# A change to a kernel

A Trainium2 kernel in Tile. Each change is traced through the code before it is run; then its result is given, and at the end why.

## The inputs

From the reference program:

~~~python
D_MODEL = 1024
BATCH = 1
SEQ = 256
DEPTH = 2
BLOCK = 128
HEAD_DIM = 64
N_HEADS_FOX = 16
N_HEADS_DIL = 16
WIDTH_FOX = N_HEADS_FOX * HEAD_DIM
WIDTH_DIL = N_HEADS_DIL * HEAD_DIM
DIL_PATTERNS = ((128, 1), (512, 4), (2048, 16))
N_HEADS_RET = 4
RET_QK_DIM = 256
RET_V_DIM = 512
RET_CHUNK = 128
ROT_BASE = 10000.0
EPS = 1e-6
NEG = -1e30
N_EVEN = (DEPTH + 1) // 2
N_ODD = DEPTH // 2
EVEN_IN = 4 * WIDTH_FOX + N_HEADS_FOX + 4 * WIDTH_DIL
EVEN_MIX = WIDTH_FOX + WIDTH_DIL
ODD_IN = 2 * N_HEADS_RET * RET_QK_DIM + 2 * N_HEADS_RET * RET_V_DIM
ODD_MIX = N_HEADS_RET * RET_V_DIM
f32 = jnp.float32
N_HEADS = 8
N_KV = 2
HPG = N_HEADS // N_KV
ATTN_W = N_HEADS * HEAD_DIM
KV_W = N_KV * HEAD_DIM
CONV_CH = D_MODEL - ATTN_W
CONV_W = 3
D_MIX = ATTN_W + CONV_CH
CMP_BLOCK = 32
CMP_STRIDE = 16
CMP_HIDDEN = 256
SEL_BLOCK = 64
SEL_TOPN = 16
WINDOW = 512
WIN_QBLOCK = 128
SEL_QCHUNK = 64
D_FF = 2816
N_EXPERTS = 8
TOP_K = 2
D_FF_EXPERT = 1408
N_DENSE = (DEPTH + 1) // 2
def setup_inputs(seed=0):
    out = dict(first_inputs(seed))
    for name, value in second_inputs(seed + 1).items():
        if name != "x":
            out[name + "_2"] = value
    return out
def setup_inputs(seed=0):
    import zlib
    import numpy as np
    out = dict(_drawn_inputs(seed))
    spreads = {}
    factors = {'even_norm': 4.29, 'cmp_pos_2': 4.638, 'cmp_b1_2': 8.0, 'cmp_b2_2': 8.0, 'odd_norm': 8.0}
    for name, (base, spread) in spreads.items():
        noise = np.random.default_rng([zlib.crc32(name.encode()), seed]).standard_normal(out[name].shape)
        drawn = base * np.exp(spread * noise) if base else spread * noise
        out[name] = jnp.asarray(drawn.astype(out[name].dtype))
    for name, factor in factors.items():
        out[name] = (out[name] * factor).astype(out[name].dtype)
    return out
~~~

## The kernel

This version passes the check below. Parts that the changes do not touch are left out, as marked.

~~~python
# ... lines 1 to 5 stand in the diff
from concourse import mybir
F32 = mybir.dt.float32
F32R = mybir.dt.float32r
BF = mybir.dt.bfloat16
I32 = mybir.dt.int32
AF = mybir.ActivationFunctionType
ALU = mybir.AluOpType
AX = mybir.AxisListType.X
S, D = 256, 1024
NEG = -1e30
# ... lines 16 to 27 stand in the diff
            t = self.raw_p.tile([128, 2048], F32, name="w_raw")
            self.nc.sync.dma_start(t[:, :ap.shape[1]], ap)
            self.raw[self.loaded] = (t, ap.shape[1])
            self.loaded += 1
    def split(self, upto):
        while self.split_to < min(upto, len(self.src)):
            self.load(self.split_to + 1)
            t, w = self.raw.pop(self.split_to)
            hi = self.hi_p.tile([128, 2048], F32R, name="w_hi")
            lo = self.lo_p.tile([128, 2048], F32R, name="w_lo")
            n = 2048 // self.pieces
# ... lines 39 to 52 stand in the diff
class Side:
    def __init__(self):
        self.queue, self.active = [], []
        self.every, self.count, self.ticks, self.delay = 1, 0, 0, 1
    def add(self, gen):
        self.queue.append([gen, self.ticks + self.delay])
    def run(self, it):
        it[1] += 1
        it[2] = next(it[0], "end")
# ... lines 62 to 67 left out
    def pump(self):
        self.count += 1
        if self.count % self.every == 0:
            self.advance()
    def advance(self):
# ... lines 73 to 76 left out
        if self.queue and self.ticks > self.queue[0][1] and (not self.active or self.active[-1][1] >= 3):
            self.active.append([self.queue.pop(0)[0], 0, None])
            self.run(self.active[-1])
    def drain(self):
        while self.queue or self.active:
            self.pre()
            self.advance()
class Stack:
    def __init__(self, nc, tc, ctx, a, out, order, dbg=None):
        self.nc, self.tc, self.a, self.out, self.dbg = nc, tc, a, out, dbg or {}
        self.const = ctx.enter_context(tc.tile_pool(name="const", bufs=1))
        self.wpools = [ctx.enter_context(tc.tile_pool(name=n, bufs=b))
# ... lines 89 to 95 stand in the diff
        self.pend = []
    def bank(self, shape):
        return self.ps.tile(shape, F32, name="ps")
    def small(self, w, name, dt=F32):
        return self.sm.tile([128, w], dt, name=name)
    def spare(self):
        return self.wpools[0].tile([128, 2048], F32, name="w_raw")[:].rearrange("p (t d) -> p t d", t=2)
    def rows(self, *aps, queue=None):
        t = self.spare()
        for i, ap in enumerate(aps):
            (queue or self.nc.gpsimd).dma_start(t[:, i, :], bass.AP(tensor=ap.tensor, offset=ap.offset,
                                                                  ap=[[0, 128], [1, D]]))
        return [t[:, i, :] for i in range(len(aps))]
    def mm3(self, out, l, r, start, stop):
        t = self.nc.tensor
        t.matmul(out, l[0], r[0], start=start, stop=False, skip_group_check=True)
        t.matmul(out, l[0], r[1], start=False, stop=False, skip_group_check=True)
        t.matmul(out, l[1], r[0], start=False, stop=stop, skip_group_check=True)
    def evac(self):
        self.side.pre()
        for f in self.pend:
            f()
        self.pend = []
    def feature_unit(self, done, chunks=2):
        self.evac()
        w = [t[:, :1024 * chunks].rearrange("p (k c) -> p k c", k=8) for t in self.W.next()]
        ps = self.bank([128, 2, S])
        for c in range(chunks):
            for k in range(8):
                self.mm3(ps[:, c, :], [t[:, k, c * 128:(c + 1) * 128] for t in w],
# ... lines 126 to 167 stand in the diff
        x, y, t = self.small(1, "rs_x"), self.small(1, "rs_y"), self.small(1, "rs_t")
        v.tensor_scalar(x[:], var, 0.5 * mul, 0.5 * eps, op0=ALU.mult, op1=ALU.add)
        yi = y[:].bitcast(I32)
        v.tensor_single_scalar(yi, x[:].bitcast(I32), 1, op=ALU.logical_shift_right)
        v.tensor_scalar(yi, yi, -1, 0x5f3759df - (1 << 22) - (1 << 31), op0=ALU.mult, op1=ALU.add)
        for _ in range(3):
            v.scalar_tensor_tensor(t[:], y[:], y[:], x[:], op0=ALU.mult, op1=ALU.mult)
            v.scalar_tensor_tensor(y[:], t[:], 1.5, y[:], op0=ALU.subtract, op1=ALU.mult)
# ... lines 176 to 178 left out
    def add_to_x(self, tt, acc, factor):
        for n, d in enumerate(self.halves()):
            xs = self.x[:, tt, d]
            if factor == 1.0:
                self.nc.vector.tensor_add(xs, xs, acc[n][:])
            else:
                self.nc.vector.scalar_tensor_tensor(xs, xs, factor, acc[n][:], op0=ALU.mult, op1=ALU.add)
    def rms(self, tt, g, out):
        xs = self.x[:, tt, :]
        ss = self.small(1, "ss")
        self.nc.scalar.activation(out, xs, AF.Square, accum_out=ss[:])
# ... lines 190 to 196 stand in the diff
        st = self.sm.tile([128, 2, 6], F32, name="ln_st")
        for n, d in enumerate(self.halves()):
            if acc is not None:
                v.scalar_tensor_tensor(xs[:, d], xs[:, d], ALPHA, acc[n][:], op0=ALU.mult, op1=ALU.add)
            if rms is not None:
                v.tensor_mul(xs[:, d], xs[:, d], rms[0][:, d])
            v.bn_stats(st[:, n, :], xs[:, d])
        mv = self.small(2, "ln_mv")
        v.bn_aggr(mv[:], st[:])
        if rms is None:
            r = self.rsqrt(mv[:, 1:2], 1.0, 1e-5)
        else:
            v.scalar_tensor_tensor(mv[:, 1:2], rms[1], 1e-5, mv[:, 1:2], op0=ALU.mult, op1=ALU.add)
# ... lines 210 to 230 stand in the diff
    def scores(self, q, kz, extra):
        S1, S0 = self.bank([128, 2, 256]), self.bank([128, 2, 128])
        for i, (a, b) in enumerate(((0, 0), (0, 1), (1, 0))):
            self.nc.tensor.matmul(S1[:], q[a][:, 128:256], kz[b][:], start=i == 0, stop=False, skip_group_check=True)
        extra(S1, S0, 1)
        for i, (a, b) in enumerate(((0, 0), (0, 1), (1, 0))):
            self.nc.tensor.matmul(S0[:], q[a][:, 0:128], kz[b][:, :, 0:128], start=i == 0, stop=False,
                                  skip_group_check=True)
# ... lines 239 to 244 left out
    def softmax(self, P, S1, S0, gate=None):
# ... lines 246 to 251 left out
        for p, src, o in ((P1, S1, 0), (P0, S0, 2)):
            for h in range(2):
                s.activation(p[:, h, :], src[:, h, :], AF.Exp, bias=mx[:, o + h:o + h + 1],
# ... lines 255 to 259 left out
        for h in range(2):
            v.tensor_scalar(P1[:, h, :], P1[:, h, :], rs[:, h:h + 1], None, op0=ALU.mult)
            s.activation(P0[:, h, :], P0[:, h, :], AF.Copy, scale=rs[:, 2 + h:3 + h])
        return P1, P0
    def transpose_p(self, P, P1, P0):
        T1, T0 = self.bank([128, 2, 2, 128]), self.bank([128, 2, 128])
# ... lines 266 to 280 left out
    def setup(self, dm):
        nc, a, c = self.nc, self.a, self.const
        self.x = c.tile([128, 2, D], F32, name="x")
        self.xs = self.spare()
        cst = c.tile([128, 328], F32, name="cst")
        g, = self.rows(a["even_norm"], queue=nc.scalar)
        for tt in range(2):
# ... lines 288 to 290 left out
        self.W.load(RAW - 2)
# ... lines 292 to 295 left out
        self.xT = [c.tile([128, 8, S], F32R, name=f"xT{i}") for i in range(2)]
        for tt in range(2):
            self.rms(tt, g, self.xs[:, tt, :])
        nc.vector.tensor_copy(self.identr[:], self.ident)
        nc.vector.tensor_copy(self.cm[:], cst[:, 128:256])
    def even(self):
        nc, a, tc = self.nc, self.a, self.tc
        with ExitStack() as ctx:
# ... lines 304 to 323 left out
            self.split_into(dm[0][:], dm[1][:], dmf[:])
            def fa_done(ps):
                z, ab, u, l = (self.xs[0:16, 0, S * i:S * i + S] for i in range(4))
                v = nc.vector
                v.tensor_scalar(z, ps[0:16, 0, :], bf[:], None, op0=ALU.add)
                v.scalar_tensor_tensor(ab, z, -1.0, z, op0=ALU.mult, op1=ALU.min)
                nc.scalar.activation(ab, ab, AF.Exp)
                v.tensor_scalar(u, ab, 1.0, None, op0=ALU.add)
                nc.scalar.activation(l, u, AF.Ln)
                v.tensor_scalar(u, u, -1.0, None, op0=ALU.add)
                v.tensor_sub(ab, ab, u)
                v.tensor_scalar(u, u, 1.0, None, op0=ALU.add)
# ... lines 336 to 338 left out
                v.scalar_tensor_tensor(l, z, 0.0, l, op0=ALU.min, op1=ALU.subtract)
                v.memset(u, 1.0)
                v.tensor_tensor_scan(z, u, l, 0.0, op0=ALU.mult, op1=ALU.subtract)
                self.split_into(cc[0][:], cc[1][:], z)
# ... lines 343 to 362 left out
            pairs, vs, gs = {}, {}, {}
            self.side.every = 2
            def qk_done(i, ps):
                q = [io.tile([128, S], F32R, name=f"q{j}") for j in range(2)]
                self.split_into(q[0][:], q[1][:], ps[:, 0, :], 0.125)
                kz = kzs[i % 2]
                for g in range(2):
                    r = slice(64 * g, 64 * g + 64)
                    self.split_into(kz[0][r, g, :], kz[1][r, g, :], ps[r, 1, :])
                pairs[i] = (q, kz)
            def v_done(i, ps):
                t = io.tile([128, 2, S], F32, name="v")
                nc.scalar.activation(t[:], ps[:], AF.Copy)
                vs[i] = t
            def g_done(i, ps):
                th = io.tile([128, 2, S], F32, name="th", bufs=1)
                nc.scalar.activation(th[:], ps[:], AF.Tanh, scale=0.5)
                t = io.tile([128, 2, S], F32, name="g")
                nc.vector.scalar_tensor_tensor(t[:], th[:], 1.0, ps[:], op0=ALU.add, op1=ALU.mult)
                gs[i] = t
            def attend(i, ch):
                q, kz = pairs.pop(i)
# ... lines 385 to 388 left out
                PT = self.transpose_p(P, P1, P0)
                yield
                o = self.o.tile([128, S], F32, name="o")
                vt = vs[ch // 2][:].rearrange("p t (c h d) -> p t c h d", c=2, h=2)[:, :, ch % 2]
                self.pv(o, PT, vt[:, 0], vt[:, 1], True, True)
                yt = P.tile([128, S], F32, name="y", bufs=1)
                nc.vector.scalar_tensor_tensor(yt[:], o[:], 0.5, gs[ch // 2][:, ch % 2, :], op0=ALU.mult, op1=ALU.mult)
                self.split_into(y[0][:, ch, :], y[1][:, ch, :], yt[:])
# ... lines 397 to 403 stand in the diff
                    for e in range(2):
# ... lines 405 to 417 stand in the diff
        nc, a, tc, v = self.nc, self.a, self.tc, self.nc.vector
        with ExitStack() as ctx:
            self.sm = ctx.enter_context(tc.tile_pool(name="sm", bufs=4))
            big = ctx.enter_context(tc.tile_pool(name="l1", bufs=1))
            y = [big.tile([128, 16, S], F32R, name=f"y{i}") for i in range(2)]
            cs = big.tile([128, 2, S], F32, name="cs")
            nc.gpsimd.dma_start(cs[:], a["cossin"])
            dec = big.tile([128, 4, S], F32, name="dec")
# ... lines 426 to 428 left out
            def rot_done(key, ps):
# ... lines 430 to 435 left out
                self.split_into(p[0][:], p[1][:], r[:])
                qk[key] = p
            def v_done(c, ps):
                if c == 0:
                    vs[0] = [io.tile([128, 2, 512], F32R, name=f"v{j}") for j in range(2)]
                d = slice(256 * c, 256 * c + 256)
                self.split_into(vs[0][0][:, :, d], vs[0][1][:, :, d], ps[:])
            def g_done(h, c, ps):
                if c == 0:
                    gs[h] = io.tile([128, 2, 512], F32, name="gs", bufs=2)
                th = io.tile([128, 2, S], F32, name="rt")
                nc.scalar.activation(th[:], ps[:], AF.Tanh, scale=0.5)
                v.scalar_tensor_tensor(gs[h][:, :, 256 * c:256 * c + 256], th[:], 1.0, ps[:], op0=ALU.add, op1=ALU.mult)
                if c == 1:
                    ready.add(h)
            def retain(h, q, k, vv):
                st = self.bank([128, 2, S])
                for sb in range(2):
                    for j in range(2):
                        l = [t[:, j, sb * 128:(sb + 1) * 128] for t in k]
                        self.mm3(st[:, sb, :], l, [t[:, j, :] for t in q], j == 0, j == 1)
# ... lines 457 to 462 left out
                self.split_into(Ap[0][:], Ap[1][:], A[:])
                yield
                o = [self.bank([128, 512]) for _ in range(2)]
                for tt, b, sb, first, last in ((0, 0, 0, True, True), (1, 1, 0, True, False), (1, 2, 1, False, True)):
                    self.mm3(o[tt][:], [t[:, b, :] for t in Ap], [t[:, sb, :] for t in vv], first, last)
                yield
                yn = io.tile([128, 2, 512], F32, name="yn")
                for tt in range(2):
# ... lines 471 to 474 left out
                    v.scalar_tensor_tensor(mr[:], mv[:, 0:1], -1.0, r[:], op0=ALU.mult, op1=ALU.mult)
                    nc.scalar.activation(yn[:, tt, :], o[tt][:], AF.Identity, bias=mr[:], scale=r[:])
                while h not in ready:
                    yield
                for tt in range(2):
                    v.scalar_tensor_tensor(yn[:, tt, :], yn[:, tt, :], 0.5, gs[h][:, tt, :], op0=ALU.mult, op1=ALU.mult)
                    ps = self.bank([128, 4, 128])
                    for c in range(4):
                        nc.tensor.transpose(ps[:, c, :], yn[:, tt, c * 128:(c + 1) * 128], self.ident)
                    d = slice(tt * 128, (tt + 1) * 128)
# ... lines 485 to 503 stand in the diff
                ms = self.small(1, "ms")
# ... lines 505 to 512 stand in the diff
        with ExitStack() as ctx:
            self.sm = ctx.enter_context(tc.tile_pool(name="sm", bufs=4))
            big = ctx.enter_context(tc.tile_pool(name="mx", bufs=1))
            cv = ctx.enter_context(tc.tile_pool(name="conv", bufs=1))
            P = ctx.enter_context(tc.tile_pool(name="mxp", bufs=2))
            two = lambda n, sh, dt=F32R, pool=None: [(pool or big).tile(sh, dt, name=f"{n}{j}") for j in range(2)]
            yc, q = two("yc", [128, 4, S]), two("q", [128, 4, S])
            osum = big.tile([128, 4, S], F32, name="osum")
# ... lines 521 to 531 left out
            def q_done(j, ps):
                self.split_into(q[0][:, 2 * j:2 * j + 2, :], q[1][:, 2 * j:2 * j + 2, :], ps[:], 0.125)
            def k_done(ps):
                for i, n in enumerate(("s", "w")):
                    for g in range(2):
                        r = slice(64 * g, 64 * g + 64)
                        self.split_into(kz[n][0][r, g, :], kz[n][1][r, g, :], ps[r, i, :])
            def v_done(ps):
                s.activation(vv[:], ps[:], AF.Copy)
            def gates_done(ps):
                th = cv.tile([32, S], F32, name="t")
                s.activation(th[:], ps[0:32, 0, :], AF.Tanh, scale=0.5)
                pt = self.bank([128, 2, 32])
                for tt in range(2):
                    nc.tensor.transpose(pt[:, tt, :], th[:, tt * 128:(tt + 1) * 128], self.ident[0:32, 0:32])
                v.tensor_scalar(gt[:], pt[:], 0.5, 0.5, op0=ALU.mult, op1=ALU.add)
# ... lines 548 to 571 left out
            def bg_done(j, ps):
                for i in range(2):
# ... lines 574 to 576 left out
                    v.tensor_scalar(t[:], z[:, 2:S + 2], wc[:, c, 2:3], None, op0=ALU.mult)
                    v.scalar_tensor_tensor(t[:], z[:, 1:S + 1], wc[:, c, 1:2], t[:], op0=ALU.mult, op1=ALU.add)
                    v.scalar_tensor_tensor(t[:], z[:, 0:S], wc[:, c, 0:1], t[:], op0=ALU.mult, op1=ALU.add)
                    v.tensor_mul(t[:], t[:], ps[:, i, :])
                    self.split_into(yc[0][:, c, :], yc[1][:, c, :], t[:])
            with tc.tile_pool(name="cmp", bufs=1) as cp:
                win = [two(f"win{c}", [128, 578], pool=cp) for c in range(2)]
                Z = two("Z", [128, 640], pool=cp)
# ... lines 585 to 600 left out
                def c_done(ps):
                    for c in range(2):
                        wb = cp.tile([128, 2, 16, 8], F32, name="wb")
                        wf = cp.tile([128, 16, 2, 15], F32, name="wf")
                        for g in range(2):
                            for par in range(2):
                                src = ps[64 * g:64 * g + 64, c, par::2].rearrange("p (m b) -> p m b", b=8)
                                dst = wb[64 * par:64 * par + 64, g]
                                if par:
                                    s.activation(dst, src, AF.Copy)
                                else:
                                    v.tensor_copy(dst, src)
# ... lines 613 to 617 left out
                        self.split_into(win[c][0][:, 0:480], win[c][1][:, 0:480],
                                        wf[:].rearrange("p j g n -> p (j g n)"))
                hid = [cp.tile([32, 2, 256], F32, name=f"hid{j}") for j in range(2)]
                def hidden(c):
                    hp = self.bank([128, 256])
                    for h in range(2):
                        self.evac()
                        w = [t[:].rearrange("p (k c) -> p k c", k=8) for t in self.W.next()]
                        for k in range(8):
                            j = 30 * (8 * h + k)
                            self.mm3(hp[:], [t[:, j:j + 128] for t in win[c]], [t[:, k, :] for t in w],
# ... lines 629 to 631 left out
                def gelu():
                    x, u = (h[:] for h in hid)
                    v.tensor_mul(u, x, x)
                    v.tensor_scalar(u, u, 0.044715, 1.0, op0=ALU.mult, op1=ALU.add)
                    v.tensor_mul(u, u, x)
                    s.activation(u, u, AF.Tanh, scale=0.7978845608028654)
                    v.scalar_tensor_tensor(u, u, 1.0, x, op0=ALU.add, op1=ALU.mult)
                    ps = self.bank([128, 2, 2, 32])
# ... lines 640 to 643 left out
                    s.activation(hT[:], ps[:], AF.Copy, scale=0.5)
                def compressed():
                    kp = self.bank([128, 15])
# ... lines 647 to 651 left out
                    v.tensor_scalar(kf[:], kp[:], b2k[:], None, op0=ALU.add)
                    for g in range(2):
                        r = slice(64 * g, 64 * g + 64)
                        hi, lo = (t[r, 64 * g:64 * g + 576].rearrange("p (a b) -> p a b", b=144)[:, :, 0:15] for t in Z)
                        src = kf[r, None, :].to_broadcast([64, 4, 15])
                        s.activation(hi, src, AF.Copy)
                        v.tensor_sub(lo, src, hi.bitcast(F32))
# ... lines 659 to 664 left out
                    vp = self.bank([128, 64])
# ... lines 666 to 673 left out
                def cmp_scores():
                    ps = self.bank([128, S])
                    for p in range(4):
                        self.mm3(ps[:], [t[:, 128 * p:128 * p + 128] for t in Z], [t[:, p, :] for t in q], p == 0, p == 3)
                    sc = cp.tile([128, S], F32, name="sc")
                    s.activation(sc[:], ps[:], AF.Copy)
                    pt = self.bank([128, 2, 8, 16])
# ... lines 681 to 691 left out
                    v.reduce_sum(sm[:], e[:], axis=AX)
                    v.reciprocal(sm[:], sm[:])
                    v.tensor_mul(sm[:], sm[:], gt[:, :, 0:8])
                    for tt in range(2):
                        v.tensor_mul(e[:, tt], e[:, tt], sm[:, tt, :, None].to_broadcast([128, 8, 16]))
                        v.tensor_mul(e[:, tt], e[:, tt], self.cmm[:, tt, None, :].to_broadcast([128, 8, 16]))
                    pb = self.bank([128, S])
                    for tt in range(2):
# ... lines 700 to 706 stand in the diff
                self.feature_unit(gates_done, 1)
                self.side.every = 2
                for p in range(4):
                    for kind in ("s", "w"):
                        self.side.add(attend(p, kind))
                self.feature_unit(c_done)
                for c in range(2):
                    hidden(c)
                gelu()
                for j in range(2):
                    for c in (2 * j, 2 * j + 1):
                        self.feature_unit(lambda ps, c=c: uc_done(c, ps))
# ... lines 719 to 725 stand in the diff
            self.side.drain()
            for p in range(4):
                o = self.o.tile([128, S], F32, name="o")
# ... lines 729 to 735 stand in the diff
        with ExitStack() as ctx:
            self.sm = ctx.enter_context(tc.tile_pool(name="sm", bufs=4))
            big = ctx.enter_context(tc.tile_pool(name="ff", bufs=1))
            io = ctx.enter_context(tc.tile_pool(name="ffio", bufs=2))
            h = [big.tile([128, 22, S], F32R, name=f"h{i}") for i in range(2)]
            def up_done(j, ps):
                th = io.tile([128, S], F32, name="th")
                nc.scalar.activation(th[:], ps[:, 0, :], AF.Tanh, scale=0.5)
                v.scalar_tensor_tensor(th[:], th[:], 1.0, ps[:, 0, :], op0=ALU.add, op1=ALU.mult)
                v.scalar_tensor_tensor(th[:], th[:], 0.5, ps[:, 1, :], op0=ALU.mult, op1=ALU.mult)
                self.split_into(h[0][:, j, :], h[1][:, j, :], th[:])
            def up_tokens(j, ps):
                th = io.tile([128, 2, 128], F32, name="th")
                pt = self.bank([128, S])
                nc.scalar.activation(th[:], ps[:, :, 0:128], AF.Tanh, scale=0.5)
                v.scalar_tensor_tensor(th[:], th[:], 1.0, ps[:, :, 0:128], op0=ALU.add, op1=ALU.mult)
                v.scalar_tensor_tensor(th[:], th[:], 0.5, ps[:, :, 128:256], op0=ALU.mult, op1=ALU.mult)
# ... lines 753 to 767 stand in the diff
        with ExitStack() as ctx:
            self.sm = ctx.enter_context(tc.tile_pool(name="sm", bufs=4))
            big = ctx.enter_context(tc.tile_pool(name="moe", bufs=1))
            io = ctx.enter_context(tc.tile_pool(name="moeio", bufs=2))
            big_ = lambda n, sh, dt=F32: big.tile([128] + sh, dt, name=n)
            iota, before, lower = big_("iota", [S]), big_("before", [2, 128], BF), big_("lower", [8, 8])
            nc.gpsimd.dma_start(iota[:], a["iota"])
            nc.gpsimd.dma_start(lower[:], a["lower"])
# ... lines 776 to 779 left out
            def route(ps):
# ... lines 781 to 783 left out
                pt = self.bank([128, 2, 32])
# ... lines 785 to 808 left out
                pp = self.bank([128, 3, 8])
# ... lines 810 to 815 left out
                v.scalar_tensor_tensor(slot[:], pp[:, 0:2, :], 1.0, sel[:], op0=ALU.add, op1=ALU.mult)
                v.tensor_scalar(slot[:], slot[:], -1.0, None, op0=ALU.add)
                v.reduce_max(mx[:, 0:1], pp[:, 2, :], axis=AX)
                v.tensor_copy(most[:], mx[:, 0:1])
            self.feature_unit(route, 1)
            self.evac()
            hp = [t[:].rearrange("p k s -> p (k s)").rearrange("p (t d) -> p t d", t=2) for t in self.xT]
            self.split_into(hp[0], hp[1], self.x[:])
            nc.gpsimd.tensor_scalar(self.x[:], self.x[:], ALPHA, None, op0=ALU.mult)
            xe = {}
            def gather(e, base):
# ... lines 827 to 832 left out
                xt = [[io.tile([128, 8, 128], F32R, name=f"xe{j}", bufs=3) for j in range(2)] for _ in range(2)]
                for k in range(0, 8, 2):
                    ps = self.bank([128, 2, 2, 128])
# ... lines 836 to 841 left out
                    for i in range(2):
                        self.split_into(xt[i][0][:, k:k + 2], xt[i][1][:, k:k + 2], ps[:, :, i])
                    yield
                DT, gs = io.tile([128, 2, 2, 128], F32R, name="DT"), self.small(2, "gs")
                pt, pg = self.bank([128, 2, 2, 128]), self.bank([128, 2])
# ... lines 847 to 856 left out
            def up(W, e):
                x, _, _ = xe[e]
                he = hes[e] = io.tile([128, 11, 128], F32, name="he")
                for j in range(0, 11, 2):
                    n = min(2, 11 - j)
                    ps = self.bank([128, 2, 2, 128])
                    for i in range(n):
                        w = [t[:].rearrange("p (k c) -> p k c", k=8) for t in W.next()]
                        for k in range(8):
                            self.mm3(ps[:, i], [t[:, k, :] for t in x], [t[:, k, :] for t in w], k == 0, k == 7)
                        self.side.pump()
                    th = io.tile([128, 2, 128], F32, name="th")
                    s.activation(th[:, :n], ps[:, :n, 0, :], AF.Tanh, scale=0.5)
                    v.scalar_tensor_tensor(th[:, :n], th[:, :n], 1.0, ps[:, :n, 0, :], op0=ALU.add, op1=ALU.mult)
                    v.scalar_tensor_tensor(he[:, j:j + n], th[:, :n], 0.5, ps[:, :n, 1, :], op0=ALU.mult, op1=ALU.mult)
                    yield
            def down(W, e):
                he = hes.pop(e)
                hT = [io.tile([128, 11, 128], F32R, name=f"hT{j}", bufs=1) for j in range(2)]
                for c in range(0, 11, 4):
                    n = min(4, 11 - c)
                    ps = self.bank([128, 4, 128])
                    for i in range(n):
                        nc.tensor.transpose(ps[:, i, :], he[:, c + i, :], self.ident)
                    self.split_into(hT[0][:, c:c + n], hT[1][:, c:c + n], ps[:, :n])
                acc = [self.bank([128, 512]) for _ in range(2)]
                for c in range(0, 11, 2):
                    n = min(2, 11 - c)
                    w = [t[:, :1024 * n].rearrange("p (k c) -> p k c", k=n) for t in W.next()]
                    for k in range(n):
                        for i in range(2):
                            self.mm3(acc[i][:], [t[:, c + k, :] for t in hT], [t[:, k, i * 512:(i + 1) * 512] for t in w],
                                     c + k == 0, c + k == 10)
                    self.side.pump()
                return acc
            def scatter(e, acc, direct=False):
                _, DT, gs = xe.pop(e)
                y = [io.tile([128, D], F32R, name=f"ye{j}", bufs=1) for j in range(2)]
                for i in range(2):
                    d = slice(512 * i, 512 * i + 512)
                    s.activation(y[0][:, d], acc[i][:], AF.Copy, scale=gs)
                    v.scalar_tensor_tensor(y[1][:, d], acc[i][:], gs, y[0][:, d].bitcast(F32), op0=ALU.mult,
                                           op1=ALU.subtract)
                yield
                for i in range(2):
                    d = slice(512 * i, 512 * i + 512)
                    for tt in range(2):
                        ps = self.bank([128, 512])
# ... lines 905 to 909 left out
                        else:
                            t = io.tile([128, 512], F32, name="part")
                            s.activation(t[:], ps[:], AF.Copy)
                            nc.gpsimd.tensor_add(self.x[:, tt, d], self.x[:, tt, d], t[:])
            def experts(W, base):
                for _ in gather(0, base):
                    pass
                run = up(W, 0)
                for e in range(8):
                    if e % 2 and e < 7:
                        self.side.add(gather(e + 1, base))
                    for _ in run:
                        pass
                    self.side.drain()
                    if e < 7:
                        run = up(W, e + 1)
                        next(run)
                    self.side.add(scatter(e, down(W, e), e == 7))
                self.side.drain()
            first = self.W.used
# ... lines 930 to 936 stand in the diff
                nc.sync.dma_start(self.out[tt * 128:(tt + 1) * 128, :], self.x[:, tt, :])
def run_all(nc, tc, a, out, order, dbg=None, upto=99):
    with ExitStack() as ctx:
        k = Stack(nc, tc, ctx, a, out, order, dbg)
        k.even()
        if upto >= 1:
            k.odd()
        if upto >= 3:
# ... lines 945 to 954 left out
def _rows(w, chunks):
    return np.concatenate([w[c * 128:(c + 1) * 128] for c in chunks], axis=1)
def _sl(a, n):
    return slice(a, a + n)
def even_weights(i):
# ... lines 960 to 962 left out
    for half in (1, 0):
        q = 4112 if half else 0
        k, v, g = (q + 1024, q + 2048, q + 3072)
        for j in range(4):
            us.append(_cols(w, _sl(v + 256 * j, 256)))
            if half and j == 0:
                us.append(_cols(w, _sl(4096, 16), zero))
            us.append(_cols(w, _sl(g + 256 * j, 256)))
            for e in (2 * j, 2 * j + 1):
                us.append(_cols(w, _sl(q + 128 * e, 128), _sl(k + 128 * e, 128)))
    us += [_rows(wo, (c, c + 1)) for c in list(range(8, 16, 2)) + list(range(0, 8, 2))]
    return us
def odd_weights(i):
    w, wo = i["odd_w_in"][0], i["odd_w_out"][0]
    us = []
    for h in range(4):
        v, g = 2048 + 512 * h, 4096 + 512 * h
        us += [_cols(w, _sl(v, 256)), _cols(w, _sl(v + 256, 256))]
        for q in (256 * h, 1024 + 256 * h):
            us.append(_cols(w, slice(q, q + 256, 2), slice(q + 1, q + 256, 2)))
        us += [_cols(w, _sl(g, 256)), _cols(w, _sl(g + 256, 256))]
    return us + [_rows(wo, (c, c + 1)) for c in range(0, 16, 2)]
def mixer_weights(i, l):
# ... lines 986 to 994 left out
    for j in range(2):
        us += [_cols(w, _sl(u + 128 * e, 128), _sl(c + 128 * e, 128)) for e in (2 * j, 2 * j + 1)]
        us.append(_cols(w, _sl(b + 256 * j, 256)))
# ... lines 998 to 1003 left out
def moe_weights(i):
    us = [_cols(np.concatenate([i["moe_router_2"][0], np.zeros((D, 120), np.float32)], axis=1), slice(None))]
    last = []
    for e in range(8):
# ... lines 1008 to 1010 left out
        us += up[:2] + last + up[2:]
        last = [_rows(d, (c, c + 1)) for c in range(0, 10, 2)] + [_rows(d, (10,))]
    return us + last
# ... lines 1014 to 1036 left out
def layout(i, upto=99):
# ... lines 1038 to 1049 left out
    for n in ("ln_in_g_2", "ln_in_b_2", "ln1_g_2", "ln1_b_2", "ln2_g_2", "ln2_b_2", "cmp_b1_2"):
# ... lines 1051 to 1063 left out
def kernel(**inputs):
    import concourse.bacc as bacc
    from concourse.bass_utils import run_bass_kernel_spmd
# ... lines 1067 to 1075 left out
~~~

## The check

Each version is built for the chip and then run in the instruction-level simulator with its race detector on. The run must end, and the outputs must be finite and agree with the reference within bounds. A version can fail by a data race, a semaphore race, a deadlock, NaN or inf, wrong values, a read of memory that it has not written, or a refusal by the build. The simulator fills memory that was never written with NaN and refuses most reads of bytes that still belong to an earlier tile. Tile gives a tile its slot at its first write; tiles of one tag take their slots in the order in which the code first writes them, while other ready work may be reordered; a deadlock over slots is found when the kernel is built.

## Change 1, to the kernel above

~~~diff
--- before.py
+++ after.py
@@ -1,5 +1,5 @@
 import math
-from contextlib import ExitStack
+from contextlib import ExitStack, nullcontext
 import numpy as np
 import concourse.bass as bass
 import concourse.tile as tile
@@ -16,12 +16,12 @@
 ALPHA = 4 ** 0.25
 RAW, HILO, AHEAD = 5, 4, 2
 class Weights:
-    def __init__(self, nc, pools, src):
-        self.nc, self.src = nc, src
+    def __init__(self, tc, pools, src):
+        self.tc, self.nc, self.src = tc, tc.nc, src
         self.raw_p, self.hi_p, self.lo_p = pools
         self.raw, self.parts = {}, {}
         self.loaded = self.split_to = self.used = 0
-        self.pieces = 2
+        self.pieces, self.after = 2, None
     def load(self, upto):
         while self.loaded < min(upto, len(self.src)):
             ap = self.src[self.loaded]
@@ -39,14 +39,17 @@
             for c in range(0, w, n):
                 d = slice(c, min(c + n, w))
                 self.nc.scalar.activation(hi[:, d], t[:, d], AF.Copy)
-                self.nc.vector.tensor_sub(lo[:, d], t[:, d], hi[:, d].bitcast(F32))
+                with self.tc.issue_after(self.after.ins) if self.after else nullcontext():
+                    self.nc.vector.tensor_sub(lo[:, d], t[:, d], hi[:, d].bitcast(F32))
             self.parts[self.split_to] = (hi, lo)
             self.split_to += 1
             self.load(self.split_to + RAW)
     def ahead(self):
         self.split(self.used + 1 + AHEAD)
-    def next(self):
-        self.ahead()
+    def next(self, ahead=True):
+        if ahead:
+            self.ahead()
+        self.split(self.used + 1)
         p = self.parts.pop(self.used)
         self.used += 1
         return p
@@ -89,7 +92,7 @@
                        for n, b in (("w_raw", RAW), ("w_hi", HILO), ("w_lo", HILO))]
         full, half = iter(range(a["wts"].shape[0])), iter(range(a["wth"].shape[0]))
         self.src = [a["wts"][next(full)] if w == 2048 else a["wth"][next(half)] for w in order]
-        self.W = Weights(nc, self.wpools, self.src)
+        self.W = Weights(tc, self.wpools, self.src)
         self.ps = ctx.enter_context(tc.tile_pool(name="ps", bufs=7, space=bass.MemoryType.PSUM))
         self.o = ctx.enter_context(tc.tile_pool(name="po", bufs=1, space=bass.MemoryType.PSUM))
         self.side = Side()
@@ -126,42 +129,52 @@
                          [t[:, k, :] for t in self.xT], k == 0, k == 7)
             self.side.pump()
         self.pend.append(lambda: done(ps))
-    def token_unit(self, done):
+    def token_units(self, *dones):
         self.evac()
-        w = [t[:].rearrange("p (k c) -> p k c", k=8) for t in self.W.next()]
-        ps = self.bank([128, 2, S])
+        ps, ws = [], []
         for tt in range(2):
-            for k in range(8):
-                self.mm3(ps[:, tt, :], [t[:, k, tt * 128:(tt + 1) * 128] for t in self.xT],
-                         [t[:, k, :] for t in w], k == 0, k == 7)
-            self.side.pump()
-        self.pend.append(lambda: done(ps))
-    def out_units(self, chunks, parts, acc=None, done=None):
+            for i in range(len(dones)):
+                if tt == 0:
+                    ws.append([t[:].rearrange("p (k c) -> p k c", k=8) for t in self.W.next()])
+                    ps.append(self.bank([128, 2, S]))
+                for k in range(8):
+                    self.mm3(ps[i][:, tt, :], [t[:, k, tt * 128:(tt + 1) * 128] for t in self.xT],
+                             [t[:, k, :] for t in ws[i]], k == 0, k == 7)
+                self.side.pump()
+        for done, p in zip(dones, ps):
+            self.pend.append(lambda done=done, p=p: done(p))
+    def out_units(self, chunks, parts, acc=None, done=None, last=4):
         first = acc is None
         if first:
             acc = [[self.bank([128, 512]) for _ in range(2)] for _ in range(2)]
         pairs = [chunks[i:i + 2] for i in range(0, len(chunks), 2)]
-        weights = lambda: [t[:].rearrange("p (k c) -> p k c", k=2) for t in self.W.next()]
-        for i, pair in enumerate(pairs[:-2] if done else pairs):
+        view = lambda ts: [t[:].rearrange("p (k c) -> p k c", k=2) for t in ts]
+        def mm(tt, n, w, k, c, stop):
+            self.mm3(acc[tt][n][:], [t[:, tt * 128:(tt + 1) * 128] for t in parts(c)],
+                     [t[:, k, n * 512:(n + 1) * 512] for t in w], first and c == chunks[0], stop)
+        for pair in pairs[:-last] if done else pairs:
             self.evac()
-            w = weights()
+            w = view(self.W.next())
             for tt in range(2):
                 for k, c in enumerate(pair):
-                    l = [t[:, tt * 128:(tt + 1) * 128] for t in parts(c)]
                     for n in range(2):
-                        self.mm3(acc[tt][n][:], l, [t[:, k, n * 512:(n + 1) * 512] for t in w],
-                                 first and i == 0 and k == 0, False)
+                        mm(tt, n, w, k, c, False)
                 self.side.pump()
         if done:
             self.evac()
-            ws = [weights(), weights()]
+            ws = [view(self.W.next(False)) for _ in pairs[-last:]]
+            units = list(zip(ws, pairs[-last:]))
             for tt in range(2):
+                for w, pair in units[:-1]:
+                    for k, c in enumerate(pair):
+                        for n in range(2):
+                            mm(tt, n, w, k, c, False)
+                w, pair = units[-1]
                 for n in range(2):
-                    for w, pair in zip(ws, pairs[-2:]):
-                        for k, c in enumerate(pair):
-                            self.mm3(acc[tt][n][:], [t[:, tt * 128:(tt + 1) * 128] for t in parts(c)],
-                                     [t[:, k, n * 512:(n + 1) * 512] for t in w], False, c == pairs[-1][-1])
-                done(tt, acc[tt])
+                    for k, c in enumerate(pair):
+                        mm(tt, n, w, k, c, c == chunks[-1])
+                self.W.after = done(tt, acc[tt])
+                self.W.split(self.W.used + (2 if tt == 0 else 3))
         return acc
     def rsqrt(self, var, mul, eps):
         v = self.nc.vector
@@ -190,7 +203,8 @@
         r = self.rsqrt(ss[:], 1.0 / D, 1e-6)
         for n, d in enumerate(self.halves()):
             self.nc.vector.scalar_tensor_tensor(out[:, d], xs[:, d], r[:], g[:, d], op0=ALU.mult, op1=ALU.mult)
-            self.transpose_half(tt, n, out[:, d])
+            ins = self.transpose_half(tt, n, out[:, d])
+        return ins
     def layer_norm(self, tt, g, b, acc=None, transpose=True, rms=None):
         v = self.nc.vector
         xs = self.x[:, tt, :]
@@ -210,21 +224,21 @@
             r = self.rsqrt(mv[:, 1:2], 1.0, 0.0)
         for n, d in enumerate(self.halves()):
             v.scalar_tensor_tensor(xs[:, d], xs[:, d], mv[:, 0:1], g[:, d], op0=ALU.subtract, op1=ALU.mult)
-            v.scalar_tensor_tensor(xs[:, d], xs[:, d], r[:], b[:, d], op0=ALU.mult, op1=ALU.add)
+            ins = v.scalar_tensor_tensor(xs[:, d], xs[:, d], r[:], b[:, d], op0=ALU.mult, op1=ALU.add)
             if transpose:
-                self.transpose_half(tt, n, xs[:, d])
+                ins = self.transpose_half(tt, n, xs[:, d])
+        return ins
     def split_into(self, hi, lo, src, scale=1.0):
         self.nc.scalar.activation(hi, src, AF.Copy, scale=scale)
         if scale == 1.0:
-            self.nc.vector.tensor_sub(lo, src, hi.bitcast(F32))
-        else:
-            self.nc.vector.scalar_tensor_tensor(lo, src, scale, hi.bitcast(F32), op0=ALU.mult, op1=ALU.subtract)
+            return self.nc.vector.tensor_sub(lo, src, hi.bitcast(F32))
+        return self.nc.vector.scalar_tensor_tensor(lo, src, scale, hi.bitcast(F32), op0=ALU.mult, op1=ALU.subtract)
     def transpose_half(self, tt, n, src):
         ps = self.bank([128, 4, 128])
         for k in range(4):
             self.nc.tensor.transpose(ps[:, k, :], src[:, k * 128:(k + 1) * 128], self.ident)
         d = slice(tt * 128, (tt + 1) * 128)
-        self.split_into(self.xT[0][:, 4 * n:4 * n + 4, d], self.xT[1][:, 4 * n:4 * n + 4, d], ps[:])
+        return self.split_into(self.xT[0][:, 4 * n:4 * n + 4, d], self.xT[1][:, 4 * n:4 * n + 4, d], ps[:])
     def dump(self, name):
         if name in self.dbg:
             self.nc.gpsimd.dma_start(self.dbg[name].rearrange("(t p) d -> p t d", p=128), self.x[:])
@@ -397,7 +411,7 @@
             for half in (1, 0):
                 for j in range(4):
                     b = half * 4 + j
-                    self.token_unit(lambda ps, b=b: v_done(b, ps))
+                    self.token_units(lambda ps, b=b: v_done(b, ps))
                     if b == 4:
                         self.feature_unit(fa_done, 1)
                     self.feature_unit(lambda ps, b=b: g_done(b, ps))
@@ -405,13 +419,14 @@
                         ch = 2 * b + e
                         self.feature_unit(lambda ps, ch=ch: (qk_done(ch, ps), self.side.add(attend(ch, ch))))
             g, = self.rows(a["odd_norm"])
+            self.xs = self.spare()
+            nc.gpsimd.memset(self.xs[:, 0, 0:1], 0.0)
             part = lambda c: [t[:, c, :] for t in y]
             acc = self.out_units(list(range(8, 16)), part)
             self.side.drain()
-            self.xs = self.spare()
             def done(tt, acc):
                 self.add_to_x(tt, acc, 1.0)
-                self.rms(tt, g, self.xs[:, tt, :])
+                return self.rms(tt, g, self.xs[:, tt, :])
             self.out_units(list(range(0, 8)), part, acc, done)
         self.dump("d0")
     def odd(self):
@@ -485,19 +500,18 @@
                     self.split_into(y[0][:, 4 * h:4 * h + 4, d], y[1][:, 4 * h:4 * h + 4, d], ps[:])
                     yield
             for h in range(4):
-                for c in range(2):
-                    self.token_unit(lambda ps, c=c: v_done(c, ps))
+                self.token_units(*(lambda ps, c=c: v_done(c, ps) for c in range(2)))
                 for key in ("q", "k"):
                     self.feature_unit(lambda ps, key=key: rot_done(key, ps))
                 self.evac()
                 self.side.add(retain(h, qk["q"], qk["k"], vs[0]))
                 for c in range(2):
-                    self.token_unit(lambda ps, h=h, c=c: g_done(h, c, ps))
+                    self.token_units(lambda ps, h=h, c=c: g_done(h, c, ps))
             self.evac()
             gf, = self.rows(a["final_norm"])
             gi, bi = self.rows(a["ln_in_g_2"], a["ln_in_b_2"])
             part = lambda c: [t[:, c, :] for t in y]
-            acc = self.out_units(list(range(0, 12)), part)
+            acc = self.out_units(list(range(0, 8)), part)
             self.side.drain()
             def done(tt, acc):
                 self.add_to_x(tt, acc, 1.0)
@@ -505,8 +519,8 @@
                 sq = io.tile([128, D], F32, name="yn")
                 nc.scalar.activation(sq[:], self.x[:, tt, :], AF.Square, accum_out=ms[:])
                 v.tensor_scalar(ms[:], ms[:], 1.0 / D, 1e-6, op0=ALU.mult, op1=ALU.add)
-                self.layer_norm(tt, gi, bi, rms=(gf, ms[:]))
-            self.out_units(list(range(12, 16)), part, acc, done)
+                return self.layer_norm(tt, gi, bi, rms=(gf, ms[:]))
+            self.out_units(list(range(8, 16)), part, acc, done)
         self.dump("d2")
     def mixer(self, l):
         nc, a, tc, v, s = self.nc, self.a, self.tc, self.nc.vector, self.nc.scalar
@@ -700,7 +714,7 @@
                         nc.tensor.transpose(pb[:, tt * 128:(tt + 1) * 128], e[:, tt].rearrange("p h n -> p (h n)"),
                                             self.ident)
                     s.activation(PcT[:], pb[:], AF.Copy)
-                self.token_unit(v_done)
+                self.token_units(v_done)
                 for j in range(2):
                     self.feature_unit(lambda ps, j=j: q_done(j, ps))
                 self.feature_unit(k_done)
@@ -719,7 +733,8 @@
                         if j == 0:
                             (compressed, cmp_scores)[c]()
                     self.feature_unit(lambda ps, j=j: bg_done(j, ps))
-            g, b = self.rows(a["ln1_g_2"][l], a["ln1_b_2"][l])
+                    if j == 0:
+                        g, b = self.rows(a["ln1_g_2"][l], a["ln1_b_2"][l])
             self.evac()
             part = lambda c: [t[:, c % 4, :] for t in (q if c < 4 else yc)]
             acc = self.out_units([4, 5, 6, 7], part)
@@ -729,7 +744,7 @@
                 nc.tensor.matmul(o[:], vblk[:, p].rearrange("p g d -> p (g d)"), PcT[:], start=True, stop=True)
                 v.tensor_add(osum[:, p, :], osum[:, p, :], o[:])
                 self.split_into(q[0][:, p, :], q[1][:, p, :], osum[:, p, :])
-            self.out_units([0, 1, 2, 3], part, acc, lambda tt, acc: self.layer_norm(tt, g, b, acc))
+            self.out_units([0, 1, 2, 3], part, acc, lambda tt, acc: self.layer_norm(tt, g, b, acc), 2)
         self.dump(f"d{3 + 2 * l}")
     def ffn(self):
         nc, a, tc, v = self.nc, self.a, self.tc, self.nc.vector
@@ -753,15 +768,12 @@
                 for tt in range(2):
                     nc.tensor.transpose(pt[:, tt * 128:(tt + 1) * 128], th[:, tt, :], self.ident)
                 self.split_into(h[0][:, j, :], h[1][:, j, :], pt[:])
-            for j in range(22):
-                if j < 2:
-                    self.token_unit(lambda ps, j=j: up_tokens(j, ps))
-                else:
-                    self.feature_unit(lambda ps, j=j: up_done(j, ps))
+            self.token_units(*(lambda ps, j=j: up_tokens(j, ps) for j in range(2)))
+            for j in range(2, 22):
+                self.feature_unit(lambda ps, j=j: up_done(j, ps))
             g, b = self.rows(a["ln2_g_2"][0], a["ln2_b_2"][0])
             part = lambda c: [t[:, c, :] for t in h]
-            acc = self.out_units(list(range(18)), part)
-            self.out_units(list(range(18, 22)), part, acc, lambda tt, acc: self.layer_norm(tt, g, b, acc))
+            self.out_units(list(range(22)), part, done=lambda tt, acc: self.layer_norm(tt, g, b, acc))
         self.dump("d4")
     def moe(self):
         nc, a, tc, v, s = self.nc, self.a, self.tc, self.nc.vector, self.nc.scalar
@@ -930,7 +942,7 @@
             experts(self.W, 0)
             rv = nc.values_load(most[0:1, 0:1])
             with tc.If(rv > 128):
-                experts(Weights(nc, self.wpools, self.src[first:]), 128)
+                experts(Weights(tc, self.wpools, self.src[first:]), 128)
             g, b = self.rows(a["ln2_g_2"][1], a["ln2_b_2"][1], queue=nc.sync)
             for tt in range(2):
                 self.layer_norm(tt, g, b, transpose=False)
~~~

### Trace

1. Hunks in order.
 - Import of `nullcontext`; `Weights` takes `tc` and keeps `after`.
 - `split` wraps the `lo` subtraction in `issue_after`; `next` gains `ahead=False`.
 - `token_unit` becomes `token_units`: several units, one bank of tag `ps` and one hi/lo pair each, `tt` outermost.
 - `out_units` gains `last`, holds that many hi/lo pairs at once, and calls `W.split` after each `done`.
 - `rms`, `layer_norm`, `split_into`, `transpose_half` return an instruction.
 - `even`: `self.xs` is taken from tag `w_raw` earlier, with a one-column memset.
 - `odd`: paired v units; output division 8+8 chunks instead of 12+4.
 - `mixer`: `g, b` rows taken after `j == 0`; `last` is 2.
 - `ffn`: paired token units; one `out_units` over 22 chunks.
 - `moe`: constructor argument.

2. Names. `Weights(tc, ...)` sets `self.nc = tc.nc`; both call sites pass `tc`, the name local to `__init__` and to `moe`. Each `done` returns something: `even` returns `rms`, `odd` returns `layer_norm`, and the mixer and ffn lambdas return `layer_norm`. Every path ends in `split_into`'s VectorE op or in `transpose_half`, so `self.after.ins` names a VectorE instruction, the engine of the wrapped `tensor_sub`. The second expert set inside `tc.If` has a fresh `after = None`, so no edge goes from inside the If to an outside instruction.

3. Hi/lo slots in `even`, HILO = 4. Let F be `used` after the last feature unit; then `split_to` = F+2. Four normal `next()` calls give used = F+4, split_to = F+6. Four `next(False)` calls split F+6 and F+7 through `self.split(self.used + 1)`, giving used = split_to = F+8. Live pairs are F+4..F+7, exactly four; F+6 and F+7 take slots of F+2 and F+3, whose matmuls are earlier. The count holds.

4. After `done(0)`, `self.W.split(self.W.used + 2)` writes hi F+8 and F+9 in code before the `tt = 1` matmuls that still read F+4..F+7. Is this a slot deadlock? The first writes wait for the release of F+4 and F+5, which needs the `tt = 1` products. Those need `acc[1]`, `y` and the four held pairs, all written already. Ahead of them on TensorE stand only the transposes of `done(0)`, which need VectorE and ScalarE work emitted before the split. Nothing they need comes from F+8. A read of a live tile is not stolen either, as a release depends on all accessors. The same shape is already exercised by raw loads: `self.load(self.split_to + RAW)` asks for five raw tiles while a spare holds a slot, so a load waits for a split later in code. The wait is finite.

5. Does the `issue_after` edge close a cycle? `lo` of F+8 follows the last VectorE op of `done(0)`. `done(0)` needs `acc[0]`, `g`, `xs` and banks; none needs `lo` F+8. `done(1)` needs `tt = 1` products from pairs already split. Later splits carry an edge to an old instruction. No cycle.

6. Raw slots, RAW = 5, in `even`. At `rows(a["odd_norm"])`, split_to = F+2 and loaded = F+7, so units F+2..F+6 precede `g` and `xs` in the tag order. `g` gets a slot once F+2 is split, `xs` once F+3 is split. Both occur in the first `out_units`, before `done`. Three slots remain for weights; F+4..F+7 load one after another and are split before `done(0)`. The old `xs` was last used in `fa_done`, whose closure ran at the evac after unit b = 4, before the rebinding. The memset writes one fp32 column in SBUF from GpSimd, legal; `rms` then writes each half by `activation(out, xs, AF.Square...)` before it reads it, so the unwritten columns are never read.

7. `odd`. `gf` and `gi, bi` are two spares at split_to = F+2; four normal pairs reach F+6, past the F+4 needed. Chunks 0..7 are heads 0 and 1, chunks 8..15 heads 2 and 3. Are heads 0 and 1 written before being read in code? The former division read chunks 8..11, head 2, before the drain; the pump count per unit is unchanged (one per `tt` per unit), and head 1 is added a whole loop trip earlier. Heads 2 and 3 are finished by `self.side.drain()` before phase two. The contents of `pre` are left out; it is called once less per head.

8. Banks, seven of tag `ps`. In the drain, `acc` holds four. If two `retain` generators overlapped there, one with two `o` banks and another with `st`, the total would be seven. Could an eighth request block for ever? `o` is released by the `Identity` activations into `yn`, `st` by the products into `A`, and the transposed `ps` by `split_into`; the printed releases ask for no new bank. `acc` needs `y`, which needs only one of the three other banks at a time. A delay, no cycle.

9. `token_units` with two units: hi/lo U, U+1 held, U+2 and U+3 split ahead by the second `next()`; four pairs, U+3 taking the slot of U-1, finished earlier. Two banks instead of one are open during three of the four pumps; counting `o` twice and `st` as well, that is five. `start` is set at k = 0 for each `tt`, in one bank of two 256-column halves. By the Trainium skill's PSUM page, the second start clears written-bits of the whole bank, not data; the first half is complete by then, since unit i finishes `tt = 0` over all k before `tt = 1` starts in its bank. Other units use other banks. Closures bind `done=done, p=p`; weight order v0, v1 is unchanged.

10. `out_units` flags. Each `acc[tt][n]` is a full bank [128, 512]. Start is `first and c == chunks[0]`; in ffn that is c = 0 in the first seven pairs, not repeated in the last four. With `acc` passed, `first` is False, so phase two accumulates. The last unit runs n outermost and stops at c == chunks[-1]. Each chunk is added once for each tt and n. Pairs: ffn 7+4 = 11, even and odd 4+4, mixer 2+2.

11. `mixer` rows: the loads go out at used = X, split_to = X+2; one spare gets its slot when X+2 is split, which the j = 1 units do. `g` and `b` are then read only by the final lambda; the printed `for g` loops sit in nested functions with their own scope. Hi/lo: used = split_to = F+4, live F+2 and F+3, so F+4 and F+5 take the slots of finished units. In ffn one spare is held with seven pairs to get a slot. After `done(1)`, `split(used + 3)` equals what the next layer's `ahead()` asks for; `min(upto, len(self.src))` bounds it.

12. Weighing. The riskiest access is the write of hi/lo F+8 while four pairs are held; `ws` already contains everything the `tt = 1` products need, so it closes. Any bank overlap in the odd drain closes by independent releases. No uninitialised read, lost partial sum or changed index was found. The remaining doubt lies in scheduler behaviour around the new edges and the unprinted generator lines. The forecast is a pass.

Verdict before the run: it passes the check (chance of passing: 85 in 100).

### Result

The version passed the check.

## Why change 1 passed

A near version deadlocked:

~~~text
DeadlockException: Deadlock detected!
Tile w_raw_3185 (needed by I-3186, InstDMACopy from kernel.py::29) is waiting for a slot of tag 'w_raw' (without tag= or offset=, a tile's tag is its name) of pool 'w_raw' (bufs=5); all of that tag's slots are held by w_raw_2928, w_raw_3011, w_raw_3084, w_raw_3136, w_raw_3177.
If the tiles on a line above must be live at the same time, raise bufs= for their tag or give some of them another tag.
  line 1083, in kernel: with tile.TileContext(nc) as tc:
~~~

From that version to this one:

~~~diff
--- before.py
+++ after.py
@@ -421,4 +421,5 @@
             g, = self.rows(a["odd_norm"])
             self.xs = self.spare()
+            nc.gpsimd.memset(self.xs[:, 0, 0:1], 0.0)
             part = lambda c: [t[:, c, :] for t in y]
             acc = self.out_units(list(range(8, 16)), part)
~~~

Rule, from the check's text: a tile gets its slot at its first write, and tiles of one tag are first written in code order.

The riskiest place is tag `w_raw`, five slots, at the end of `even`. With F as `used` after the last feature unit, the order is F+2..F+6, `g`, `xs`, F+7 and on, because `nc.gpsimd.memset(self.xs[:, 0, 0:1], 0.0)` makes the first write there. At `done(0)`, `g`, `xs` and F+8..F+10 fill the five slots. F+11 and F+12 wait, but `done(0)` needs neither.

Without the memset, `xs` is first written by the Square activation of `rms` in `done(0)`, after the load of F+12 in code. The slots are then held by `g` and F+8..F+11: five, matching the message, whose waiting tile w_raw_3185 is a DMA load and so likely F+12. It needs the release of F+8, whose `tensor_sub` on `lo` waits through `issue_after` for the end of `done(0)`, which needs `xs`. The cycle closes. The message gives the tag and the holders; which unit each holder is, is a likely reading from the count. The build found that deadlock, so it yields no program for a chip.

The trace in hindsight. The forecast was right. Step 6 decided it: "`g` gets a slot once F+2 is split, `xs` once F+3 is split" is the order that holds. It treats the memset only as a legal write, though, and does not say that this line fixes the order. Step 5's "none needs `lo` F+8" is true only because of that order. Step 8 rests on left-out lines: the release of `st` and how far two `retain` generators overlap. Step 7 leaves the contents of `pre` open. The result settles the doubt in step 12 about the scheduler and the new edges for this build.

To carry over. When a change delays a split behind `issue_after`, list the tiles of the shared tag in order of first write, and check that every tile the awaited work writes comes before any load that needs that split's slot.
